# A change to a kernel

A Trainium2 kernel in Tile. Each change is traced through the code before it is run; then its result is given, and at the end why.

## The inputs

From the reference program:

~~~python
D_MODEL = 1024
BATCH = 1
SEQ = 512
DEPTH = 1
CHUNK = 64
Q_BLOCK = 128
NORM_EPS = 1e-5
POOL_WIDTH = D_MODEL // 2
POOL_WINDOWS = (2, 4, 8, 16)
POOL_GROUPS = len(POOL_WINDOWS)
POOL_GROUP_DIM = POOL_WIDTH // POOL_GROUPS
DIFF_HEADS = 4
DIFF_HEAD_DIM = 64
DIFF_V_DIM = 2 * DIFF_HEAD_DIM
DIFF_WIDTH = DIFF_HEADS * DIFF_V_DIM
QK_WIDTH = DIFF_HEADS * 2 * DIFF_HEAD_DIM
MIX_WIDTH = POOL_WIDTH + DIFF_WIDTH
IN_WIDTH = POOL_WIDTH + 2 * QK_WIDTH + DIFF_WIDTH
ROT_DIM = DIFF_HEAD_DIM // 4
ROPE_THETA = 500000.0
MEM_LEN = 256
X_HEADS = 4
X_HEAD_DIM = D_MODEL // X_HEADS
N_EXPERTS = 32
TOP_K = 4
D_EXPERT = D_MODEL
SWIGLU_ALPHA = 1.702
SWIGLU_LIMIT = 7.0
EXPERT_BLOCK = 128
HEAD_DIM = 64
RWKV_HEADS = 12
RWKV_WIDTH = RWKV_HEADS * HEAD_DIM
DECAY_LORA = 64
ICLR_LORA = 64
GATE_LORA = 128
ATTN_GROUPS = ((128, 1), (512, 4), (2048, 16))
HEADS_PER_GROUP = 4
ATTN_HEADS = HEADS_PER_GROUP * len(ATTN_GROUPS)
ATTN_WIDTH = ATTN_HEADS * HEAD_DIM
ATTN_BLOCK = 128
def setup_inputs(seed=0):
    out = dict(first_inputs(seed))
    for name, value in second_inputs(seed + 1).items():
        if name != "x":
            out[name + "_2"] = value
    return out
def setup_inputs(seed=0):
    import zlib
    import numpy as np
    out = dict(_drawn_inputs(seed))
    spreads = {}
    factors = {'lambda_k2': 5.774,
     'xattn_norm_g': 8.0,
     'mem_norm_g': 6.171,
     'b_gu': 32.221,
     'b_down': 35.615,
     'g_post_mix_2': 3.784,
     'w2_2': 8.0,
     'lnx_w_2': 4.282,
     'lnx_b_2': 8.0,
     'g_pre_ffn_2': 2.891,
     'g_post_ffn_2': 3.934,
     'ffn_norm_g': 4.378,
     'b_router': 6.622}
    for name, (base, spread) in spreads.items():
        noise = np.random.default_rng([zlib.crc32(name.encode()), seed]).standard_normal(out[name].shape)
        drawn = base * np.exp(spread * noise) if base else spread * noise
        out[name] = __import__('jax').numpy.asarray(drawn.astype(out[name].dtype))
    for name, factor in factors.items():
        out[name] = (out[name] * factor).astype(out[name].dtype)
    return out
~~~

## The kernel

This version passes the check below. Parts that the changes do not touch are left out, as marked.

~~~python
import math
from contextlib import ExitStack
import ml_dtypes
import numpy as np
import concourse.bass as bass
import concourse.tile as tile
from concourse import mybir
from concourse.masks import make_identity
F32 = mybir.dt.float32
F32R = mybir.dt.float32r
BF16 = mybir.dt.bfloat16
I32 = mybir.dt.int32
# ... lines 13 to 18 left out
S = 512
D = 1024
NT = 4
KD = 8
# ... lines 23 to 49 left out
NVEC = _o
# ... lines 51 to 55 left out
def _consts():
    parts = []
    off = 0
    def add(name, a):
# ... lines 60 to 63 left out
        parts.append(a)
    one = np.ones((128, 1), np.float32)
# ... lines 66 to 70 left out
    ang = np.arange(S, dtype=np.float32)[:, None] * inv2[None]
# ... lines 72 to 92 left out
def _masks():
# ... lines 94 to 96 left out
    for b in range(4):
        d = pb[b][:, None] - perm[None, :]
        parts.append(np.where((d >= 0) & (d <= 128), 0.0, NEG))
    d = pb[0][:, None] - pb[0][None, :]
    parts.append(np.where(d >= 0, 0.0, NEG))
    parts.append(np.where((d >= 0) & (d % 16 == 0), 0.0, NEG))
    return np.concatenate(parts, axis=1).astype(ml_dtypes.bfloat16)
CONST = _consts()
def pack(i):
# ... lines 106 to 109 left out
    o["mem"] = g["mem"][0]
    o["vecs"] = np.ascontiguousarray(np.concatenate([_cols(g[n]) for n, _ in _VECS], axis=1))
# ... lines 112 to 115 left out
    o["w_pin"] = _wT(w[:, :512])
    o["w_qkv"] = _wN(w[:, 512:])
    o["w_pool"] = np.ascontiguousarray(g["w_pool"][0].transpose(1, 0, 2)).reshape(128, 512)
# ... lines 119 to 142 left out
    o["w_gab"] = _wT(c(4864, 2048))
    o["w2"] = g["w2_2"][0]
    o["a2"] = g["a2_2"][0]
    o["g2"] = g["g2_2"][0]
    o["w_a"] = _wT(g["w_a_2"][0])
    o["w_b"] = _wT(g["w_b_2"][0], 512)
    o["w_out2"] = _wN(g["w_out_2"][0])
    w = g["w_ffn_in_2"][0].reshape(8, 128, 2, 22, 128)
    o["w_fi"] = np.ascontiguousarray(w.transpose(3, 2, 1, 0, 4)).reshape(44, 128, 1024)
    o["w_fo"] = _wN(g["w_ffn_out_2"][0])
    o["b_ada"] = g["b_ada_2"].reshape(1, 6144)
    o["consts"] = CONST
    o["masks"] = _masks()
    return o
class Fill:
    def __init__(self, *gens):
        self.gens, self.debt = list(gens), 0.0
    def add(self, gen):
        self.gens.append(gen)
    def __call__(self, us):
        self.debt += us
        while self.debt > 0 and self.gens:
            try:
                self.debt -= next(self.gens[0])
            except StopIteration:
                self.gens.pop(0)
        if not self.gens:
            self.debt = 0.0
    def flush(self):
        while self.gens:
            self(1e6)
        self.debt = 0.0
def run(gen):
    for _ in gen:
        pass
class K:
    def __init__(self, tc, I, out, ctx):
        self.tc, self.nc, self.I, self.out, self.ctx = tc, tc.nc, I, out, ctx
        self.const = ctx.enter_context(tc.tile_pool(name="const", bufs=1))
        self.res = ctx.enter_context(tc.tile_pool(name="res", bufs=1))
        self.vecs = self.const.tile([128, NVEC], F32, name="vecs")
        self.ident = self.const.tile([128, 128], F32, name="ident")
        self.ones = self.const.tile([128, 512], F32, name="ones")
        self.xres = self.res.tile([128, NT, D], F32, name="xres")
        self.psp = ctx.enter_context(tc.tile_pool(name="psp", bufs=8, space=PSUM))
        self.dp = ctx.enter_context(tc.tile_pool(name="dp", bufs=1, space=DRAM))
        self.bg = None
        self.later = []
        self.active = []
    def pool(self, c, name, **kw):
        return c.enter_context(self.tc.tile_pool(name=name, bufs=1, reuse_waits="tile", **kw))
    def pools(self, c, tag, t, raw, hl, wide=1024):
        self.b_t, self.b_raw, self.b_hl, self.wide = t, raw, hl, wide
        self.wp = self.pool(c, "wp" + tag)
        self.tp = self.pool(c, "tp" + tag)
        self.mp = self.pool(c, "mp" + tag)
    def t(self, name, dt=F32, n=512):
        return self.tp.tile([128, 512], dt, tag="t", name=name, bufs=self.b_t)[:, :n]
    def bank(self):
        return self.psp.tile([128, 512], F32, tag="ps", name="ps")
    def small(self, name, shape, dt=F32, bufs=2):
        return self.mp.tile(shape, dt, tag=name, name=name, bufs=bufs)
    def load_consts(self):
# ... lines 206 to 216 stand in the diff
        self.nc.scalar.dma_start(out=t, in_=self.I["consts"][:, o:o + w])
        return t
    def vec(self, name, j=0, n=1):
        o, w = VEC[name]
        return self.vecs[:, o + j:o + j + n]
    def weight(self, ap, n=None):
        nc = self.nc
        n = n or self.wide
        raw = self.wp.tile([128, self.wide], F32, tag="wraw", name="wraw", bufs=self.b_raw)
        nc.sync.dma_start(out=raw[:, :n], in_=ap)
        hi = self.wp.tile([128, self.wide], F32R, tag="whi", name="whi", bufs=self.b_hl)
        lo = self.wp.tile([128, self.wide], F32R, tag="wlo", name="wlo", bufs=self.b_hl)
        nc.scalar.copy(hi[:, :n], raw[:, :n])
        nc.vector.tensor_tensor(out=lo[:, :n], in0=raw[:, :n], in1=hi[:, :n], op=ALU.subtract)
        return hi, lo
    def weights(self, aps, n=None, ahead=1):
        q, i = [], 0
        for j in range(len(aps)):
            while i < len(aps) and i <= j + ahead:
                q.append(self.weight(aps[i], n))
                i += 1
            if self.bg is not None:
                self.bg(1.0)
            yield q.pop(0)
    def after(self, f):
        self.later.append(f)
    def run_later(self):
        fs, self.later = self.later, []
        for f in fs:
            f()
    def start(self, gen):
        self.active.append(gen)
        self.advance(gen)
    def advance(self, gen):
        try:
            next(gen)
        except StopIteration:
            self.active.remove(gen)
    def step(self):
        for gen in list(self.active):
            self.advance(gen)
    def drain(self):
        while self.active:
            self.step()
    def mm3(self, ps, a, b, first, last):
        nc = self.nc
        ah, al = a
        bh, bl = b
        nc.tensor.matmul(ps, ah, bh, start=first, stop=False)
        nc.tensor.matmul(ps, ah, bl, start=False, stop=False)
        nc.tensor.matmul(ps, al, bh, start=False, stop=last)
    def gemm_T(self, wchunks, x, kk, ntok, evac, width=128, ahead=1):
        j = 0
        n = kk * width
        for hi, lo in self.weights(wchunks, n, ahead):
            for f in range(width // 128):
                ps = self.bank()
                for k in range(kk):
                    c = slice(k * width + f * 128, k * width + f * 128 + 128)
                    self.mm3(ps[:, :ntok], (hi[:, c], lo[:, c]), (x[0](k), x[1](k)), k == 0, k == kk - 1)
                    if k % 2 == 1 and k < kk - 1:
                        yield 6 * ntok / 2400
                self.run_later()
                evac(j, ps[:, :ntok])
                j += 1
                yield 6 * ntok / 2400
    def gemm_N(self, wchunks, x, ntt, evac, n=512, kk=2, tail=1, ahead=1):
        nc = self.nc
        pss = [self.bank() for _ in range(ntt)]
        nch = len(wchunks)
        held = []
        def part(c, hi, lo, tt):
            ts = slice(tt * 128, tt * 128 + 128)
            for k in range(kk):
                g = c * kk + k
                ks = slice(k * n, k * n + n)
                self.mm3(pss[tt][:, :n], (x[0](g)[:, ts], x[1](g)[:, ts]), (hi[:, ks], lo[:, ks]),
                         g == 0, g == nch * kk - 1)
        for c, (hi, lo) in enumerate(self.weights(wchunks, kk * n, ahead)):
            if c < nch - tail:
# ... lines 297 to 299 left out
                self.run_later()
            else:
                held.append((c, hi, lo))
        for tt in range(ntt):
            for c, hi, lo in held:
                part(c, hi, lo, tt)
            self.run_later()
            self.step()
            evac(tt, pss[tt][:, :n])
# ... lines 309 to 322 left out
    def rstd(self, ss, eps):
        nc = self.nc
        r = self.small("rstd", [128, 1], F32, 8)
        nc.gpsimd.tensor_scalar(out=r, in0=ss[:, 0:1], scalar1=ss[:, 1:2], scalar2=1.0 / D, op0=ALU.add, op1=ALU.mult)
        nc.gpsimd.tensor_scalar_add(out=r, in0=r, scalar1=float(eps))
        nc.gpsimd.tensor_tensor(out=r, in0=r, in1=self.mhalf[:, 0:1], op=ALU.pow)
        return r
    def norm(self, xs, tt, eps, ev, ss=None):
        if ss is None:
            ss = self.sums()
            for hf in range(2):
                self.square(ss, hf, xs[hf])
        r = self.rstd(ss, eps)
        yield
        yield from self.turn([(xs, self.scale(r))], tt, ev)
    def scale(self, r):
        dg = self.t("dg", n=128)
        self.nc.vector.tensor_scalar_mul(out=dg, in0=self.ident, scalar1=r)
        return dg
    def turn(self, terms, tt, ev):
        pss = []
        for kq in range(2):
            ps = self.bank()
            for k in range(4):
                c = slice(k * 128, k * 128 + 128)
                for i, (xs, dg) in enumerate(terms):
                    self.nc.tensor.matmul(ps[:, c], xs[kq][:, c], dg, start=i == 0, stop=i == len(terms) - 1)
            pss.append(ps)
        yield
        yield from ev(tt, pss)
    def halves(self, pool, nt, tag="h"):
        hi = [pool.tile([128, 4, nt * 128], F32R, tag=tag, name="hh", bufs=4) for _ in range(2)]
        lo = [pool.tile([128, 4, nt * 128], F32R, tag=tag, name="hl", bufs=4) for _ in range(2)]
        return hi, lo, (lambda k: hi[k // 4][:, k % 4, :], lambda k: lo[k // 4][:, k % 4, :])
    def evac_norm(self, hi, lo, a, b=None):
        nc = self.nc
        def f(tt, pss):
            ts = slice(tt * 128, tt * 128 + 128)
            ks = []
            for kq, ps in enumerate(pss):
                t = self.t("nf").rearrange("p (k t) -> p k t", k=4)
                bc = lambda v: v[:, kq * 4:kq * 4 + 4].unsqueeze(2).to_broadcast([128, 4, 128])
                nc.vector.tensor_tensor(out=t, in0=ps.rearrange("p (k t) -> p k t", k=4), in1=bc(a), op=ALU.mult)
                if b is not None:
                    nc.gpsimd.tensor_tensor(out=t, in0=t, in1=bc(b), op=ALU.add)
                nc.scalar.copy(hi[kq][:, :, ts], t)
                ks.append(t)
            yield
            for kq, t in enumerate(ks):
                nc.vector.tensor_tensor(out=lo[kq][:, :, ts], in0=t, in1=hi[kq][:, :, ts], op=ALU.subtract)
        return f
    def x_half(self, tt, hf):
        return self.xres[:, tt, hf * 512:(hf + 1) * 512]
    def x_halves(self, tt):
        return [self.x_half(tt, hf) for hf in range(2)]
    def add_res(self, tt, ps, c0, n=512):
        x = self.xres[:, tt, c0:c0 + n]
        self.nc.vector.tensor_tensor(out=x, in0=x, in1=ps, op=ALU.add)
    def phase1(self):
        nc, tc, I = self.nc, self.tc, self.I
        p = self.mp
        mixh, mixl = {}, {}
        c1 = ExitStack()
        hp = self.pool(c1, "hA")
        invf = self.cst(p, "invf")
        rcnt = self.cst(hp, "rcnt")
        hi, lo, h = self.halves(hp, NT)
        ev = self.evac_norm(hi, lo, self.vec("attn_norm_g", 0, 8))
# ... lines 391 to 404 stand in the diff
            nc.scalar.copy(u[:, 16:], ps)
            cur = u
            lead = 16
            for st in range(g + 1):
                sh = 1 << st
                nx = hp.tile([128, 16 + S], F32, tag="pw", name="pw", bufs=2)
                lead = lead - sh
                nc.vector.tensor_tensor(out=nx[:, 16 - lead:], in0=cur[:, 16 - lead:],
                                        in1=cur[:, 16 - lead - sh:16 + S - sh], op=ALU.add)
                cur = nx
            w = 2 << g
            mx = self.t("pm")
            nc.vector.scalar_tensor_tensor(out=mx, in0=cur[:, 16:], scalar=1.0 / w, in1=u[:, 16:],
                                           op0=ALU.mult, op1=ALU.subtract)
            t16 = hp.tile([128, 16], F32, tag="pt", name="pt", bufs=2)
            nc.vector.tensor_tensor(out=t16, in0=cur[:, 16:32], in1=rcnt[:, g * 16:(g + 1) * 16], op=ALU.mult)
            nc.vector.tensor_tensor(out=mx[:, :16], in0=t16, in1=u[:, 16:32], op=ALU.subtract)
            def product():
                ps2 = self.bank()
                nc.tensor.matmul(ps2, wpool[:, g * 128:(g + 1) * 128], mx, start=True, stop=True)
# ... lines 425 to 431 stand in the diff
        nc.vector.tensor_copy(posf, pos)
        ang = p.tile([128, NT, 8], F32, name="ang")
        nc.vector.tensor_tensor(out=ang, in0=posf.unsqueeze(2).to_broadcast([128, NT, 8]),
                                in1=invf.unsqueeze(1).to_broadcast([128, NT, 8]), op=ALU.mult)
        cos, sin = self.sincos(p, ang, [128, NT, 8])
        def rope(x):
            for tt in range(NT):
                v = x[tt].rearrange("p (m d) -> p m d", m=8)
                x1, x2 = v[:, :, 0:8], v[:, :, 8:16]
                cb = cos[:, tt, :].unsqueeze(1).to_broadcast([128, 8, 8])
                sb = sin[:, tt, :].unsqueeze(1).to_broadcast([128, 8, 8])
                a = [p.tile([128, 8, 8], F32, tag=f"ro{i}", name=f"ro{i}", bufs=2) for i in range(4)]
                nc.vector.tensor_tensor(out=a[0], in0=x1, in1=cb, op=ALU.mult)
                nc.vector.tensor_tensor(out=a[1], in0=x2, in1=sb, op=ALU.mult)
                nc.vector.tensor_tensor(out=a[2], in0=x2, in1=cb, op=ALU.mult)
                nc.vector.tensor_tensor(out=a[3], in0=x1, in1=sb, op=ALU.mult)
                nc.vector.tensor_tensor(out=x1, in0=a[0], in1=a[1], op=ALU.subtract)
                nc.vector.tensor_tensor(out=x2, in0=a[2], in1=a[3], op=ALU.add)
        q, kk, v = ([self.t(n) for _ in range(NT)] for n in ("q", "kk", "v"))
        def qkv(j, dst):
            run(self.gemm_N([I["w_qkv"][j, c] for c in range(4)], h, NT, lambda tt, ps: nc.scalar.copy(dst[tt], ps)))
        qkv(0, q)
        qkv(1, kk)
        rope(q)
        qkv(2, v)
        rope(kk)
        memn = []
        for tt in range(2):
            ss = self.sums()
            memn.append([self.t("memn") for _ in range(2)])
            for hf in range(2):
                self.square(ss, hf, memt[tt][:, hf * 512:hf * 512 + 512])
            r = self.rstd(ss, 1e-5)
            for hf in range(2):
                nc.scalar.activation(out=memn[tt][hf], in_=memt[tt][:, hf * 512:hf * 512 + 512], func=AF.Copy, scale=r)
        c1.close()
        c2 = ExitStack()
        ap = self.pool(c2, "atA")
        at = lambda name, n=512: ap.tile([128, 512], F32, tag="at", name=name, bufs=16)[:, :n]
        mhi, mlo, m = self.halves(ap, 2, "m")
        qT, kT = [], []
        for t, dst, sc in ((q, qT, 0.125), (kk, kT, 1.0)):
            for hh in range(4):
                ps = self.bank()
                for tt in range(NT):
                    nc.tensor.transpose(ps[:, tt * 128:(tt + 1) * 128], t[tt][:, hh * 128:(hh + 1) * 128], self.ident)
                d = self.t("qkT")
                if sc != 1.0:
                    nc.scalar.mul(d, ps, sc)
                else:
                    nc.scalar.copy(d, ps)
                dst.append(d)
        ev = self.evac_norm(mhi, mlo, self.vec("mem_norm_g", 0, 8))
        for tt in range(2):
            self.start(self.turn([(memn[tt], self.ident)], tt, ev))
        self.drain()
        self.ckT = [self.t("ckT") for _ in range(4)]
        self.cv = [[self.t("cv") for _ in range(2)] for _ in range(2)]
        def kv():
            yield from self.gemm_T([I["w_ck"][j] for j in range(8)], m, KD, M,
                                   lambda j, ps: nc.scalar.copy(self.ckT[j // 2][:, (j % 2) * M:(j % 2) * M + M], ps))
            for j in range(2):
                yield from self.gemm_N([I["w_cv"][j, c] for c in range(4)], m, 2,
# ... lines 495 to 508 left out
        nc.tensor.matmul(psl[:, 0:1], self.ones[0:1, 0:128], nl, start=True, stop=True)
# ... lines 510 to 513 left out
        def scores(hh, qb):
            n = (qb + 1) * 128
            es, rs = [], []
            for m_ in range(2):
# ... lines 518 to 528 left out
                es.append(e)
                rs.append(sm)
# ... lines 531 to 536 left out
        def turned(avs):
            aT = []
            for kb in range(4):
# ... lines 540 to 544 left out
                aT.append(t)
            return aT
        def values(hh, aT):
            po = self.bank()
            ss = p.tile([128, NT], F32, tag="dss", name="dss", bufs=2)
            for qb in range(4):
                qs = slice(qb * 128, qb * 128 + 128)
# ... lines 552 to 554 left out
            for qb in range(4):
                qs = slice(qb * 128, qb * 128 + 128)
# ... lines 557 to 564 left out
        def out(hh, o):
            ps = self.bank()
            for qb in range(4):
                qs = slice(qb * 128, qb * 128 + 128)
# ... lines 569 to 572 left out
        ss = [self.sums() for _ in range(NT)]
# ... lines 574 to 576 left out
        fill = Fill(kv(), self.gemm_N([I["w_out"][0, c] for c in range(4)], mix, NT, first))
        prev = None
        for hh in range(5):
            avs = []
            for qb in range(4):
                if hh < 4:
                    avs.append(scores(hh, qb))
# ... lines 584 to 596 left out
        hp = self.pool(c3, "hB")
        hi, lo, h = self.halves(hp, NT)
# ... lines 599 to 603 left out
        run(self.gemm_N([I["w_out"][1, c] for c in range(4)], mix, NT, last, tail=3))
        self.drain()
# ... lines 606 to 630 left out
    def phase2(self, cx, ox, c3, h):
        nc, I = self.nc, self.I
# ... lines 633 to 642 left out
        qgen = self.gemm_T([I["w_cq"][j] for j in range(8)], h, KD, S, evac)
        q = Fill(qgen)
        def scores(hh):
            es = [self.t("ce") for _ in range(2)]
# ... lines 647 to 660 left out
        def turned(es):
            pT = []
            for mt in range(2):
# ... lines 664 to 669 left out
                pT.append(t)
# ... lines 671 to 680 left out
        co = Fill(self.gemm_N([I["w_co"][0, c] for c in range(4)], o, NT, lambda tt, ps: self.add_res(tt, ps, 0)))
# ... lines 682 to 696 left out
        run(self.gemm_N([I["w_co"][1, c] for c in range(4)], o, NT, lambda tt, ps: self.start(self.route(tt, ps)), tail=3))
        self.drain()
        cx.close()
        self.route_end()
    def route_begin(self):
        nc, I = self.nc, self.I
# ... lines 703 to 705 left out
        self.xg = [xp.tile([128, D], F32, name=f"xg{j}") for j in range(3)]
# ... lines 707 to 720 left out
        r["bd"] = p.tile([32, D], F32, name="bd")
        nc.scalar.dma_start(out=r["bd"], in_=I["b_down"])
        r["gb"] = [self.t("gb") for _ in range(2)]
# ... lines 724 to 729 left out
        self.h3d = self.dp.tile([S, D], F32, name="h3d")
# ... lines 731 to 735 left out
    def route(self, tt, ps):
# ... lines 737 to 745 left out
        xT = [self.t("rxT") for _ in range(2)]
# ... lines 747 to 757 left out
        for k in range(KD):
            nc.tensor.matmul(pl, xT[k // 4][:, (k % 4) * 128:(k % 4) * 128 + 128], r["wr"][:, k, :], start=k == 0, stop=k == KD - 1)
# ... lines 760 to 786 left out
        for t2 in range(tt):
            nc.tensor.matmul(pr, self.ones[:, 0:128], r["mask"][:, t2], start=False, stop=t2 == tt - 1)
# ... lines 789 to 819 left out
    def gather(self, e):
        self.nc.gpsimd.indirect_dma_start(
            out=self.xg[e % 3], out_offset=None, in_=self.h3d[:, :],
            in_offset=bass.IndirectOffsetOnAxis(ap=self.tok_i[:, e:e + 1], axis=0),
            bounds_check=S - 1, oob_is_err=False)
    def route_rest(self):
# ... lines 826 to 828 left out
        for tt in range(NT):
            nc.tensor.matmul(pc, self.ones[:, 0:128], r["mask"][:, tt], start=tt == 0, stop=tt == NT - 1)
        cmax = p.tile([128, 1], F32, name="cmax")
        nc.vector.tensor_reduce(out=cmax, in_=pc, axis=AX.X, op=ALU.max)
        nc.vector.tensor_copy(self.cmax_i, cmax)
        gd = p.tile([128, NT, E], F32, name="gd")
        G = r["V"][:, :, :, 1, :]
        ovm = p.tile([128, NT, 4], F32, name="ovm")
        nc.vector.tensor_scalar(out=ovm, in0=r["rk"], scalar1=127.5, scalar2=None, op0=ALU.is_gt)
        for tt in range(NT):
            nc.vector.tensor_reduce(out=gd[:, tt], in_=G[:, tt].rearrange("p k e -> p e k"), axis=AX.X, op=ALU.add)
        pt = self.bank()
        for tt in range(NT):
            nc.tensor.transpose(pt[0:E, tt * 128:(tt + 1) * 128], gd[:, tt], self.ident)
        gT = self.t("gT")[0:E]
        nc.scalar.copy(gT, pt[0:E])
        for tt in range(NT):
            nc.vector.tensor_tensor(out=G[:, tt], in0=G[:, tt], in1=ovm[:, tt].unsqueeze(2).to_broadcast([128, 4, E]), op=ALU.mult)
            nc.vector.tensor_reduce(out=self.gov[:, tt], in_=G[:, tt].rearrange("p k e -> p e k"), axis=AX.X, op=ALU.add)
        for tt in range(NT):
            for hf in range(2):
                ps = self.bank()
                nc.tensor.matmul(ps, gT[:, tt * 128:(tt + 1) * 128], r["bd"][:, hf * 512:hf * 512 + 512], start=True, stop=True)
                self.add_res(tt, ps, hf * 512)
        self.cr.close()
    def ada(self):
        nc, I = self.nc, self.I
        p = self.mp
        c2 = p.tile([128, KD], F32, name="c2")
        nc.scalar.dma_start(out=c2, in_=I["c2"])
        cs = p.tile([128, KD], F32, name="cs")
        nc.scalar.activation(out=cs, in_=c2, func=AF.Silu)
        self.mod = self.const.tile([128, 48], F32, name="mod")
        self.gg = [[self.const.tile([128, 512], F32, name=f"gg{a}{b}") for b in range(2)] for a in range(2)]
        return self.ada_steps(cs)
    def ada_steps(self, cs):
        nc, I = self.nc, self.I
        p = self.mp
        for cc in range(6):
            acc = p.tile([128, 1024], F32, tag="acc", name="acc", bufs=1)
            for k in range(KD):
                raw = p.tile([128, 1024], F32, tag="araw", name="araw", bufs=2)
                nc.sync.dma_start(out=raw, in_=I["w_ada"][cc, k])
                if k == 0:
                    nc.gpsimd.tensor_scalar_mul(out=acc, in0=raw, scalar1=cs[:, 0:1])
                else:
                    nc.scalar.mul(raw, raw, cs[:, k:k + 1])
                    nc.gpsimd.tensor_tensor(out=acc, in0=acc, in1=raw, op=ALU.add)
                yield 1.0
            ps = self.bank()
            for j in range(8):
                nc.tensor.matmul(ps[:, j:j + 1], acc[:, j * 128:(j + 1) * 128], self.ones[:, 0:1], start=True, stop=True)
            nc.vector.tensor_tensor(out=self.mod[:, cc * 8:(cc + 1) * 8], in0=ps[:, 0:8], in1=self.vec("b_ada_2", cc * 8, 8), op=ALU.add)
            if cc % 3 == 2:
                a = cc // 3
                for hf in range(2):
                    br = self.t("brow")[0:1]
                    c0 = cc * 1024 + hf * 512
                    nc.scalar.dma_start(out=br, in_=I["b_ada"][:, c0:c0 + 512])
                    ps = self.bank()
                    nc.tensor.matmul(ps, self.ones[:, 0:128], acc[:, hf * 512:hf * 512 + 512], start=True, stop=False)
                    nc.tensor.matmul(ps, self.ones[0:1, 0:128], br, start=False, stop=True)
                    gp = self.t("gp")
                    nc.scalar.dma_start(out=gp, in_=I["rows"][2 + a, hf * 512:(hf + 1) * 512].partition_broadcast(128))
                    nc.vector.tensor_tensor(out=self.gg[a][hf], in0=ps, in1=gp, op=ALU.mult)
            yield 1.0
# ... lines 895 to 901 stand in the diff
            self.route_rest()
    def overflow(self, cnt):
        nc, tc, I = self.nc, self.tc, self.I
        xd = self.dp.tile([KD, 128, S], F32, name="ovx")
        hd = self.dp.tile([KD, 128, S], F32, name="ovh")
        with tc.If(cnt > 128), ExitStack() as c:
            p = self.pool(c, "ov")
            new = lambda name: p.tile([128, 512], F32, tag="ov", name=name, bufs=13)
            for tt in range(NT):
                for b in range(2):
                    x, xT = new("ovr"), new("ovt")
                    nc.sync.dma_start(out=x, in_=self.h3d[tt * 128:(tt + 1) * 128, b * 512:b * 512 + 512])
                    ps = self.bank()
                    for k in range(4):
                        nc.tensor.transpose(ps[:, k * 128:(k + 1) * 128], x[:, k * 128:(k + 1) * 128], self.ident)
                    nc.scalar.copy(xT, ps)
                    nc.sync.dma_start(out=xd[b * 4:b * 4 + 4, :, tt * 128:(tt + 1) * 128].rearrange("k p t -> p k t"),
                                      in_=xT.rearrange("p (k t) -> p k t", k=4))
            with tc.For_i(0, E, 1) as e:
                g = p.tile([128, NT], F32, name="ovg")
                nc.vector.tensor_copy(g.unsqueeze(2), self.gov[:, :, bass.ds(e, 1)])
                def product(src, x, bias=None):
                    pss = [[self.bank() for _ in range(2)] for _ in range(NT)]
                    for k in range(KD):
                        xk = new("ovk")
                        nc.sync.dma_start(out=xk, in_=x[k])
                        for j in range(2):
                            w = new("ovw")
                            c = (k % 2) * 1024 + j * 512
                            nc.sync.dma_start(out=w, in_=src(k // 2)[:, c:c + 512])
                            for tt in range(NT):
                                nc.tensor.matmul(pss[tt][j], xk[:, tt * 128:(tt + 1) * 128], w, start=k == 0,
                                                 stop=bias is None and k == KD - 1)
                    for j in range(2 if bias is not None else 0):
                        br = new("ovb")[0:1]
                        nc.sync.dma_start(out=br, in_=I["b_gu"][bass.ds(e, 1), bias + j * 512:bias + j * 512 + 512])
                        for tt in range(NT):
                            nc.tensor.matmul(pss[tt][j], self.ones[0:1, 0:128], br, start=False, stop=True)
                    return pss
                for half in range(2):
                    pss = product(lambda c: I["w_gu"][bass.ds(e, 1), half, c].squeeze(0), xd, half * 1024)
                    hs = []
                    for tt in range(NT):
                        a, u, hb = new("ova"), new("ovu"), new("ovhb")
                        nc.vector.tensor_scalar_min(out=a, in0=pss[tt][0], scalar1=7.0)
                        nc.vector.tensor_scalar(out=u, in0=pss[tt][1], scalar1=7.0, scalar2=-7.0, op0=ALU.min, op1=ALU.max)
                        nc.scalar.activation(out=a, in_=a, func=AF.Silu, scale=1.702)
                        nc.vector.scalar_tensor_tensor(out=hb, in0=u, scalar=1.0, in1=a, op0=ALU.add, op1=ALU.mult)
                        hs.append(hb)
                    for k in range(4):
                        ps = self.bank()
                        for tt in range(NT):
                            nc.tensor.transpose(ps[:, tt * 128:(tt + 1) * 128], hs[tt][:, k * 128:(k + 1) * 128], self.ident)
                        hT = new("ovhT")
                        nc.scalar.mul(hT, ps, 1.0 / 1.702)
                        nc.sync.dma_start(out=hd[half * 4 + k], in_=hT)
                pss = product(lambda c: I["w_down"][bass.ds(e, 1), c].squeeze(0), hd)
                for tt in range(NT):
                    for j in range(2):
                        x = self.x_half(tt, j)
                        nc.vector.scalar_tensor_tensor(out=x, in0=pss[tt][j], scalar=g[:, tt:tt + 1], in1=x, op0=ALU.mult, op1=ALU.add)
    def moe_bias(self, xp):
        nc, I = self.nc, self.I
        bhl = xp.tile([64, 2 * D], F32R, name="bhl")
        for c in range(4):
            cs = slice(c * 512, c * 512 + 512)
# ... lines 968 to 979 left out
    def phase4(self):
        nc, tc, I = self.nc, self.tc, self.I
        p = self.mp
        def xT(e):
            x = self.xg[e % 3]
            hi = [self.t("xTh", F32R) for _ in range(2)]
            lo = [self.t("xTl", F32R) for _ in range(2)]
# ... lines 987 to 992 left out
        def product(pss, weights, x, last=False):
            for c, (hi, lo) in enumerate(weights):
                hi = hi.rearrange("p (k g c) -> p k g c", k=2, g=2)
                lo = lo.rearrange("p (k g c) -> p k g c", k=2, g=2)
                for k in range(2):
                    kk = 2 * c + k
                    xs = slice((kk % 4) * 128, (kk % 4) * 128 + 128)
                    a = (x[0][kk // 4][:, xs], x[1][kk // 4][:, xs])
                    for g, ps in enumerate(pss):
                        nc.tensor.matmul(ps, a[0], hi[:, k, g], start=kk == 0, stop=False)
                        nc.tensor.matmul(ps, a[0], lo[:, k, g], start=False, stop=False)
                    for g, ps in enumerate(pss):
                        nc.tensor.matmul(ps, a[1], hi[:, k, g], start=False, stop=last and kk == 7)
                self.step()
                if c == 1:
                    self.run_later()
        def gu(e, x, half):
            pss = [self.bank(), self.bank()]
            product(pss, self.weights([I["w_gu"][e, half, c] for c in range(4)]), x)
            for g, ps in enumerate(pss):
                self.bias_mm(ps, e, half * 1024 + g * 512)
            g_, u_, h = self.t("g_"), self.t("u_"), self.t("hb")
            nc.vector.tensor_scalar_min(out=g_, in0=pss[0], scalar1=7.0)
            nc.vector.tensor_scalar(out=u_, in0=pss[1], scalar1=7.0, scalar2=-7.0, op0=ALU.min, op1=ALU.max)
# ... lines 1017 to 1026 left out
        def down(e, hts, w=None):
            py = [self.bank(), self.bank()]
            w = w or self.weights([I["w_down"][e, c] for c in range(4)])
# ... lines 1030 to 1033 left out
            for g in range(2):
# ... lines 1035 to 1043 left out
                ys.append((hi, lo))
            return oneh, ys
        def to_tokens(ps, rows, tt, g, start=True):
# ... lines 1047 to 1060 left out
        def last_rows(rows):
            gb = [self.t("fgb") for _ in range(2)]
# ... lines 1063 to 1080 left out
        for e in range(E):
            hA = gu(e, xs[e], 0)
            if e == 0:
                cnt = nc.values_load(self.cmax_i[0:1, 0:1], min_val=0, max_val=S)
# ... lines 1085 to 1092 left out
            if e > 0:
# ... lines 1094 to 1096 left out
                rows.append(down(e - 1, ht))
# ... lines 1098 to 1100 left out
        w = self.weights([I["w_down"][E - 1, c] for c in range(4)], ahead=2)
        first = next(w)
        self.drain()
# ... lines 1104 to 1108 left out
        next(g)
        rows.append(down(E - 1, last, again()))
        run(g)
# ... lines 1112 to 1116 left out
    def mod_cols(self, gname, shift, scale):
        nc = self.nc
        a = self.small("modA", [128, KD], F32, 2)
# ... lines 1120 to 1122 left out
    def combine(self, ev):
# ... lines 1124 to 1127 left out
        def chain(tt):
            pin = self.tc.keep_in_program_order
            for i in range(2):
                pin(nc.gpsimd.tensor_scalar(out=m[:, tt, i:i + 1], in0=s[:, tt, i, 0:1], scalar1=s[:, tt, i, 1:2], scalar2=1.0 / D,
# ... lines 1132 to 1137 left out
        for tt in range(NT):
            self.start(chain(tt))
        self.drain()
        nc.gpsimd.tensor_tensor(out=r[:, :, 0], in0=m[:, :, 0], in1=self.mhalf, op=ALU.pow)
        return r
    def rwkv_prep(self, h, sp, fill):
        nc, tc, I = self.nc, self.tc, self.I
# ... lines 1145 to 1160 left out
        nc.scalar.dma_start(out=wa2[0:64], in_=I["w2"])
# ... lines 1162 to 1184 left out
        gemm = Fill(self.gemm_T([I["w_sh"][j] for j in range(20)], h, KD, S, shift_evac))
# ... lines 1186 to 1190 left out
        def take(f):
            used.append(f)
# ... lines 1193 to 1200 left out
        def lora(q):
            fs = slice(q * 128, q * 128 + 128)
# ... lines 1203 to 1241 left out
        def operands(q, kk):
# ... lines 1243 to 1257 left out
            for h2 in range(2):
                r = slice(64 * h2, 64 * h2 + 64)
# ... lines 1260 to 1287 left out
        def products(q, AR, BK):
# ... lines 1289 to 1293 left out
            for h2 in range(2):
                own = slice(64 * h2, 64 * h2 + 64)
                oth = slice(64 - 64 * h2, 128 - 64 * h2)
                nc.gpsimd.tensor_copy(AM4[own, :, h2], AR4[own, :, 0, :])
                for b in range(2):
# ... lines 1299 to 1304 left out
                    cs = slice(b * 4, b * 4 + 4)
                    bc = lambda m, r: m[r].unsqueeze(1).to_broadcast([m[r].shape[0], 4, 64])
                    nc.vector.tensor_tensor(out=MR4[:, cs, h2], in0=p4[:, :, 1, :], in1=bc(incl, slice(0, 128)), op=ALU.mult)
                    nc.vector.tensor_tensor(out=AM4[oth, cs, h2], in0=p4[oth, :, 0, :], in1=bc(strict, oth), op=ALU.mult)
                    nc.vector.tensor_tensor(out=NT3[own, cs], in0=p4[own, :, 0, :], in1=bc(strict, own), op=ALU.mult)
            for h2 in range(2):
                own = slice(64 * h2, 64 * h2 + 64)
# ... lines 1312 to 1339 left out
    def rwkv_inverse(self, sp):
# ... lines 1341 to 1380 left out
        def both(a, x):
            ps = self.bank()
            for h2 in range(2):
                own = slice(64 * h2, 64 * h2 + 64)
                for c in range(8):
                    cs = slice(c * 64, c * 64 + 64)
# ... lines 1387 to 1391 left out
        for q in range(7):
# ... lines 1393 to 1403 left out
            if q + 2 < 6:
                nxt.append(load(q + 2))
            prev = (Uq, w)
            yield 3.0
    def rwkv_chain(self, sp):
# ... lines 1409 to 1424 left out
        heads = [(hd, hd // 2, slice(64 * (hd % 2), 64 * (hd % 2) + 64), slice(hd // 2 * 64, hd // 2 * 64 + 64),
                  slice(hd * 64, hd * 64 + 64)) for hd in range(12)]
        nxt = load(0)
        for c in range(8):
# ... lines 1429 to 1436 left out
            for hd, q, own, qs, hs in heads:
                nc.tensor.matmul(psR[own, qs], AM[:, hs], X[:, hs], start=True, stop=True)
# ... lines 1439 to 1445 left out
            for hd, q, own, qs, hs in heads:
# ... lines 1447 to 1451 left out
            if c < 7:
                psN = self.bank()
                for hd, q, own, qs, hs in heads:
                    nc.tensor.matmul(psN[own, qs], BK[:, hs], X[:, hs], start=True, stop=True)
                nc.vector.tensor_tensor(out=S1, in0=pd, in1=psN[:, :384].rearrange("p (q t) -> p q t", q=6), op=ALU.add)
            psY = self.bank()
            for hd, q, own, qs, hs in heads:
                o = psY[own, qs]
                nc.tensor.matmul(o, S0[own, q, :], R[own, q, :], start=True, stop=False)
                nc.tensor.matmul(o, X[:, hs], MR[:, hs], start=False, stop=True)
            half, cc = c // 4, c % 4
            for d in range(3):
                if cc == 0:
                    self.Y[half, d] = self.t("Y")
                y = self.Y[half, d].rearrange("p (q t) -> p q t", q=2)
                nc.scalar.copy(y[:, :, cc * 64:cc * 64 + 64], psY[:, d * 128:d * 128 + 128].rearrange("p (q t) -> p q t", q=2))
            yield c, 0.3
    def rwkv_out(self, half):
        nc = self.nc
        hs = slice(half * 256, half * 256 + 256)
        ld = []
        for d in range(3):
            g, bv = self.t("og"), self.t("obv")
            for t, src in ((g, self.dG), (bv, self.dBV)):
                nc.sync.dma_start(out=t.rearrange("p (q t) -> p q t", q=2), in_=src[2 * d:2 * d + 2, :, hs].rearrange("q p t -> p q t"))
            Y = self.Y[half, d]
# ... lines 1478 to 1482 left out
            ld.append((g, bv, sq, Y))
            yield 1.0
        ps = self.bank()
# ... lines 1486 to 1491 left out
        for d in range(3):
# ... lines 1493 to 1495 left out
            for j in range(2):
                q, js = 2 * d + j, slice(j * 256, j * 256 + 256)
# ... lines 1498 to 1501 left out
    def attn_qk(self, h, qp, sp):
        nc, I = self.nc, self.I
# ... lines 1504 to 1521 left out
        return self.gemm_T([I["w_qk2"][j] for j in range(12)], h, KD, S, evac)
    def attn_v(self, h):
        nc, I = self.nc, self.I
        self.dVv = self.dp.tile([S, 768], F32, name="dVv")
# ... lines 1526 to 1531 left out
        yield from self.gemm_N([I["w_v2a"][0, c] for c in range(4)], h, NT, v_evac(0, 512), ahead=0)
        yield from self.gemm_N([I["w_v2b"][0, c] for c in range(2)], h, NT, v_evac(512, 256), n=256, kk=4, ahead=0)
    def attn(self, sp, ap):
# ... lines 1535 to 1539 left out
        for b in range(4):
# ... lines 1541 to 1543 left out
            v.append(vt)
        self.ao = ([], [])
        yield 2.0
        def scores(j, b):
            s1, s2 = self.bank(), self.bank()
            bs = slice(b * 128, b * 128 + 128)
            def score(o, hd, ks):
                r = slice((hd % 2) * 64, (hd % 2) * 64 + 64)
                nc.tensor.matmul(o, self.qkT[hd // 2][r, bs], self.qkT[6 + hd // 2][r, ks], start=True, stop=True)
            score(s1, j, slice(0, 512))
# ... lines 1554 to 1577 left out
        def values(j, pT):
# ... lines 1579 to 1583 left out
            for g in range(2):
                hd = 4 * (g + 1) + j
                for b in range(4):
                    bs = slice(b * 128, b * 128 + 128)
                    nc.tensor.matmul(o[:, bs], v[b][:, hd * 64:hd * 64 + 64], pT[4 + g][:, bs], start=False, stop=g == 1 and b == 3)
            if j % 2 == 1:
# ... lines 1590 to 1594 left out
                self.ao[0].append(hi)
                self.ao[1].append(lo)
        s1, s2, pe = [], [], {}
        def step(j, b):
            if s2:
                jb, *a = s2.pop()
                pe.setdefault(jb, []).append(weigh(*a))
            if s1:
                jb, *a = s1.pop()
                s2.append((jb, *exps(*a)))
            if b < 4 and j < 4:
                s1.append((j, *scores(j, b)))
        step(0, 0)
        yield 1.6
        for j in range(4):
# ... lines 1610 to 1617 left out
            for kt in range(6):
                pT.append(turned(pe[j], kt))
# ... lines 1620 to 1628 left out
    def post_norm(self, tt, y0, ps, gg, ss, out=None):
# ... lines 1630 to 1641 left out
    def stage_p(self):
        nc, tc, I = self.nc, self.tc, self.I
# ... lines 1644 to 1648 left out
        hp = self.pool(ch, "hP", side="right")
        hi, lo, h = self.halves(hp, NT)
        a, b = self.mod_cols("g_pre_mix_2", 0, 1)
        r = self.combine(self.evac_norm(hi, lo, a, b))
        vgen = Fill(self.attn_v(h))
# ... lines 1654 to 1656 left out
        for tt in range(NT):
# ... lines 1658 to 1660 left out
        with ExitStack() as c2:
# ... lines 1662 to 1667 left out
            gates = self.gemm_T([I["w_gab"][j] for j in range(16)], h, KD, S, gevac, ahead=2)
            f = Fill(self.attn_qk(h, qp, sp), gates)
# ... lines 1670 to 1674 left out
            self.run_later()
# ... lines 1676 to 1682 left out
        with ExitStack() as c2:
            sp = self.pool(c2, "spC")
            cm, ca = ExitStack(), ExitStack()
            def rest():
                yield from gates
                self.run_later()
# ... lines 1689 to 1691 left out
            f, fo = Fill(rest()), Fill()
# ... lines 1693 to 1710 left out
        with ExitStack() as c2:
# ... lines 1712 to 1714 left out
            run(self.gemm_T([I["w_b"][0], I["w_b"][1]], ao, 2, S, bevac, 512))
            ym = [[yp.tile([128, 512], F32R, tag="ym", name="ym", bufs=12) for _ in range(6)] for _ in range(2)]
            for q in range(6):
                for half in range(2):
                    hs = slice(half * 256, half * 256 + 256)
                    self.split(ym[0][q][:, hs], ym[1][q][:, hs], self.Y[half, q // 2][:, (q % 2) * 256:(q % 2) * 256 + 256])
# ... lines 1721 to 1728 left out
            run(self.gemm_T([I["w_a"][j] for j in range(8)], (lambda k: ym[0][k], lambda k: ym[1][k]), 6, S, aevac))
            cy.close()
            ca.close()
            ys, ss = {}, [self.sums() for _ in range(NT)]
# ... lines 1733 to 1735 left out
            run(self.gemm_N([I["w_out2"][0, k] for k in range(4)], m, NT, first))
            cf = ExitStack()
            hp = self.pool(cf, "hF", side="right")
            hi, lo, h = self.halves(hp, NT)
# ... lines 1740 to 1744 left out
            run(self.gemm_N([I["w_out2"][1, k] for k in range(4)], m, NT, lambda tt, ps: self.start(last(tt, ps)), tail=4))
            self.drain()
        c.close()
        return cf, h
    def stage_f(self, cf, h):
        nc, I = self.nc, self.I
        with ExitStack() as c:
# ... lines 1752 to 1754 left out
            def evac(j, ps):
                if j % 2 == 0:
                    t = ap.tile([128, 512], F32, name=f"act{j // 2}")
                    nc.scalar.activation(out=t, in_=ps, func=AF.Silu)
                    act.append(t)
                else:
                    nc.vector.tensor_tensor(out=act[-1], in0=act[-1], in1=ps, op=ALU.mult)
            run(self.gemm_T([I["w_fi"][j] for j in range(44)], h, KD, S, evac))
            cf.close()
            ys, ss = {}, [self.sums() for _ in range(NT)]
# ... lines 1765 to 1773 left out
            for j in range(2):
# ... lines 1775 to 1780 left out
                run(self.gemm_N([I["w_fo"][j, k] for k in range(11)], x, NT, last, tail=2 if j else 1))
            self.drain()
# ... lines 1783 to 1789 left out
def kernel(**inputs):
# ... lines 1791 to 1793 left out
    arrays, I = {}, {}
# ... lines 1795 to 1797 left out
        I[name] = nc.dram_tensor("in_" + name, a.shape, mybir.dt.from_np(a.dtype), kind="ExternalInput").ap()
    out = nc.dram_tensor("out_0", (S, D), F32, kind="ExternalOutput").ap()
# ... lines 1800 to 1802 left out
    return r.results[0]["out_0"].reshape(1, S, D)
~~~

## The check

Each version is built for the chip and then run in the instruction-level simulator with its race detector on. The run must end, and the outputs must be finite and agree with the reference within bounds. A version can fail by a data race, a semaphore race, a deadlock, NaN or inf, wrong values, a read of memory that it has not written, or a refusal by the build. The simulator fills memory that was never written with NaN and refuses most reads of bytes that still belong to an earlier tile. Tile gives a tile its slot at its first write; tiles of one tag take their slots in the order in which the code first writes them, while other ready work may be reordered; a deadlock over slots is found when the kernel is built.

## Change 1, to the kernel above

~~~diff
--- before.py
+++ after.py
@@ -206,11 +206,15 @@
         nc = self.nc
         for tt in range(NT):
             nc.sync.dma_start(out=self.xres[:, tt, :], in_=self.I["x"][tt * 128:(tt + 1) * 128, :])
-        nc.scalar.dma_start(out=self.vecs, in_=self.I["vecs"])
+            if tt == 0:
+                nc.scalar.dma_start(out=self.vecs, in_=self.I["vecs"])
+        nc.vector.memset(self.ones, 1.0)
         make_identity(nc, self.ident)
-        nc.vector.memset(self.ones, 1.0)
         self.mhalf = self.const.tile([128, NT], F32, name="mhalf")
         nc.gpsimd.memset(self.mhalf, -0.5)
+        ps = self.bank()
+        for _ in range(8):
+            nc.tensor.matmul(ps, self.ones[:, 0:128], self.ones, start=True, stop=True)
     def cst(self, pool, name):
         o, w = CF[name]
         t = pool.tile([128, w], F32, name="c_" + name)
@@ -391,14 +395,7 @@
         for tt in range(NT):
             self.start(self.norm(self.x_halves(tt), tt, 1e-5, ev))
             self.step()
-        self.drain()
-        memt = []
-        for tt in range(2):
-            t = hp.tile([128, D], F32, name=f"mem{tt}")
-            nc.scalar.dma_start(out=t, in_=I["mem"][tt * 128:(tt + 1) * 128, :])
-            memt.append(t)
         wpool = self.t("wpool")
-        nc.scalar.dma_start(out=wpool, in_=I["w_pool"])
         def pool_evac(g, ps):
             u = hp.tile([128, 16 + S], F32, tag="pu", name="pu", bufs=2)
             nc.gpsimd.memset(u[:, :16], 0.0)
@@ -425,7 +422,32 @@
                 mixh[g], mixl[g] = self.t("mixh", F32R), self.t("mixl", F32R)
                 self.split(mixh[g], mixl[g], ps2, self.vec("pool_scale", g))
             self.after(product)
-        run(self.gemm_T([I["w_pin"][j] for j in range(4)], h, KD, S, pool_evac))
+        def early():
+            ws = self.weights([I["w_pin"][j] for j in range(4)], ahead=2)
+            for jj in (0, 2):
+                w2 = [next(ws), next(ws)]
+                if jj == 0:
+                    nc.scalar.dma_start(out=wpool, in_=I["w_pool"])
+                pss = [self.bank(), self.bank()]
+                for half in range(2):
+                    hs = slice(half * 256, half * 256 + 256)
+                    for j in range(2):
+                        wh, wl = w2[j]
+                        for k in range(KD):
+                            c = slice(k * 128, k * 128 + 128)
+                            self.mm3(pss[j][:, hs], (wh[:, c], wl[:, c]), (h[0](k)[:, hs], h[1](k)[:, hs]), k == 0, k == KD - 1)
+                        if half == 0:
+                            self.run_later()
+                    self.drain()
+                for j in range(2):
+                    pool_evac(jj + j, pss[j])
+        early()
+        self.bg = Fill(self.ada())
+        memt = []
+        for tt in range(2):
+            t = hp.tile([128, D], F32, name=f"mem{tt}")
+            nc.scalar.dma_start(out=t, in_=I["mem"][tt * 128:(tt + 1) * 128, :])
+            memt.append(t)
         pos = p.tile([128, NT], I32, name="pos")
         nc.scalar.dma_start(out=pos, in_=I["pos"])
         posf = p.tile([128, NT], F32, name="posf")
@@ -895,7 +917,6 @@
     def stage_a(self):
         with ExitStack() as c:
             self.pools(c, "A", 28, 4, 3)
-            self.bg = Fill(self.ada())
             self.phase2(*self.phase1())
             self.bg.flush()
             self.bg = None
~~~

### Trace

1. The diff, hunk by hunk.
 - `load_consts`: the `vecs` DMA moves into the x loop at `tt == 0`. The `ones` memset moves ahead of `make_identity`. Eight fp32 matmuls write one new bank (tag "ps"), which nothing reads.
 - `phase1`, norm loop: `self.drain()` goes. The `mem` DMAs (tiles `mem0` and `mem1` in `hp`) and the `wpool` DMA move later.
 - `early()` replaces `gemm_T` over `w_pin`: weights taken in pairs with `ahead=2` (tags whi, wlo, wraw), two banks per pair, each written in two 256-column halves.
 - `self.bg = Fill(self.ada())` moves from `stage_a` to after `early()`.

2. Warm-up matmuls. Operands are `self.ones[:, 0:128]` and `self.ones`, both fp32 SBUF, with output [128,512] fp32, exactly one 2 KiB bank. Is `ones` written first? The line `nc.vector.memset(self.ones, 1.0)` stands above them, so Tile has the read-after-write. Each matmul has `start=True`, so nothing accumulates. The bank's next owner is written first by TensorE, whose matmuls complete in program order as the Trainium skill's PSUM page states. Its own `start=True` overwrites there. Legal and harmless.

3. `vecs` is still loaded whole, at the first trip, before any `self.vec(...)`. Closed.

4. Is `h` complete where `early` reads it, now that the drain is gone? Resumes of `norm`:
 - The first runs the squares and `rstd`.
 - The second runs `scale` and the `turn` matmuls.
 - The third runs the hi copies.
 - The fourth runs the lo subtraction and ends.

 Each trip of the loop does `start` plus `step`:
 - After tt=0, n0 has had 2 resumes.
 - After tt=1, n0 has 3 and n1 has 2.
 - After tt=2, n0 is finished, n1 has 3 and n2 has 2.
 - After tt=3, n1 is finished, n2 has 3 and n3 has 2.

 Half 0 reads `[:, 0:256]`, the columns of tt 0 and 1, and both hi and lo of those are written. `self.drain()` stands after the j loop of half 0, so n2 and n3 are written before half 1 reads 256:512. At jj=2 all is done. No unwritten read.

5. Does the second half's `start` spoil the first half in the same bank? The `mm3` calls for `pss[j][:, 0:256]` run k = 0..7 to the end, then the other j in its own bank, and only then comes the `start` for columns 256:512. The PSUM page says `first_mm` clears the bits of the whole bank but not the data. The first group takes no further matmul, so its finished sums stay. Had the halves been interleaved over k, they would have been lost; they are not. `pool_evac` then reads the full `pss[j]`, 512 columns, all written.

6. Banks. When `early` begins, n3 holds 2 (its evacuation is pending) and n2's were read by its third resume. `pss` adds 2. The drain takes no new bank, because n2 and n3 are past `turn`. At jj=2 `run_later` runs product 0 and product 1, one bank each, beside the 2 of `pss`. The count stays below 8.

7. Weight slots, the sharpest question: `self.pools(c, "A", 28, 4, 3)` gives whi and wlo 3 slots each and wraw 4. `w2 = [next(ws), next(ws)]`: the first `next` has j=0 and loads weights 0, 1, 2; the second has j=1 and loads weight 3. The fourth `whi` is thus written in the code before any matmul reads weight 0. Can that become a cycle?
 - The copy into whi 3 needs whi 0 released.
 - whi 0's last reader is the half 1, j=0 matmul of jj=0.
 - That matmul needs weight 0, the hi and lo columns of tt 2 and 3, and bank `pss[0]`. None of these needs whi 3 or wlo 3.
 - A slot is taken at the first write and other ready work may pass it, so the ACT copies of n3's hi and the DVE subtractions can be placed ahead of the blocked copy and subtraction.
 - Weight 3's raw is the fourth of 4 wraw slots, so its DMA does not block either.
 - Within whi, no later write is needed before whi 0 is released; the next is `w_qkv`'s.

 So the wait is one-way: weight 3 is simply converted late, and jj=2 uses it after. It would hang if the program order of ACT or of DVE were kept rigidly, which the rules given for slots do not do.

8. `wpool`: its DMA is issued at jj=0, ahead of the first `pool_evac`. The first product runs at jj=2's `run_later`. Written before read.

9. Deferred products. At jj=2, half 0, j=0 both queued products run; those of g=2 and g=3 remain in `later`. Who runs them? `gemm_N` of `qkv(0, q)` calls `self.run_later()` at c=0. Two banks beside its four is 6 of 8. `mixh[2]` and `mixh[3]` exist well before `w_out`. Each `product` closes over its own call's `g` and `mx`, so no late binding.

10. "pu" and "pw" have 2 buffers. `pool_evac(0)` finishes with `u` inside itself (the last read is `in1=u[:, 16:32]`), and `product` reads only `mx`. Two calls in a row are safe.

11. `mem` tiles: written after `early`, read by `square` and the activation in the `memn` loop, before `c1.close()`. Closed.

12. `ada` later. `self.bg` is None during `early`, from `__init__`, so `weights` skips it. `ada` makes `mod` and `gg` in `const`, and `c2` and `cs` in `mp`, now with `hA` open. `ang` and `posf` are already taken from `mp` with `hA` open, so lazily added tiles in an outer pool are nothing new. The steps yield 6 × 9 = 54 times. The printed weight calls after it are 12 (qkv) + 8 + 8 + 8 (w_out) + 8 (cq) + 8 (co) = 52, so the last two yields fall to `self.bg.flush()` after `phase2`, still inside the pools. `mod` and `gg` are complete before the later stages.

13. Tag "t" with 28 slots. The cc=2 end (resume 27) now lands at 12 + 8 + 4 + 3, the third chunk of the second `w_cv`, instead of the first. Named live tiles there, with only the mix tiles of the four pool groups counted: v 4, mix 8, qT and kT at the most 8, ckT 4, cv 2, together 26. One `brow` and one `gp` make 28, and the next pair reuses them after the matmul and the multiply. By then some qT and kT should be spent. Lines 510 to 576 are left out, so other "t" users there cannot be counted; this is the residual doubt. At the late flush `phase2` has ended and few such tiles remain.

14. Bank use of `ada`'s moved ends: resume 18 falls in ck, 36 in the second `w_out`, 45 at the first `w_co` weight. Each needs one bank for a moment, with at most four held by a `gemm_N`. Nothing exceeds eight on the printed lines.

15. Weighing. The riskiest new access is half 0 reading `h` without the full drain; the step schedule leaves n0 and n1 finished, and `self.drain()` before half 1 closes the rest. The whi fourth load is the nearest thing to a deadlock and resolves through reordering. Shifted `ada` timing leaves a small slot risk in unseen lines. The forecast is a pass, with deadlock as the second possibility.

Verdict before the run: it passes the check (chance of passing: 85 in 100).

### Result

The version passed the check.

## Why change 1 passed

A near version read memory that it had not written, or went out of bounds:

~~~text
RuntimeError: Attempt to read data for sbuf tensor wpool_217 (id: 43) accessed memory that's uninitialized
~~~

From that version to this one:

~~~diff
--- before.py
+++ after.py
@@ -427,4 +427,6 @@
             for jj in (0, 2):
                 w2 = [next(ws), next(ws)]
+                if jj == 0:
+                    nc.scalar.dma_start(out=wpool, in_=I["w_pool"])
                 pss = [self.bank(), self.bank()]
                 for half in range(2):
@@ -447,5 +449,4 @@
             nc.scalar.dma_start(out=t, in_=I["mem"][tt * 128:(tt + 1) * 128, :])
             memt.append(t)
-        nc.scalar.dma_start(out=wpool, in_=I["w_pool"])
         pos = p.tile([128, NT], I32, name="pos")
         nc.scalar.dma_start(out=pos, in_=I["pos"])
~~~

The easiest place to break is `wpool`. The old DMA stood before the `w_pin` product; this change removes it and runs `pool_evac` inside `early()`. `pool_evac` queues `product`, which reads `wpool[:, g * 128:(g + 1) * 128]`. The two products queued at `jj == 0` run inside `early()`, at the `self.run_later()` of `jj == 2`, half 0, j = 0. So `wpool` must be written before that point. The added `nc.scalar.dma_start(out=wpool, in_=I["w_pool"])` under `if jj == 0` does so.

The near version issued that DMA after `early()`, below the `mem` loads. Its message names `wpool_217` as uninitialized, and the differing lines move only this DMA. The first reader is likely the `product` for g = 0; the message names the tensor, not the instruction. The deciding rule is the checker's refusal of a read before any write. Tile orders a read only after writes that the code has already made.

The removed `self.drain()` is covered too: half 0 reads the columns of tt 0 and 1, both finished, and the drain after half 0 completes tt 2 and 3 before half 1.

On a chip. No chip run of this version is shown, and a pass in the simulator leaves that open.

The trace in hindsight. The forecast was right. Step 8 decides it: the DMA at `jj == 0` precedes the first product at `jj == 2`. Step 15 ranks half 0's read of `h` as riskiest instead, though the near version failed at `wpool`.



The recount agrees: n0 and n1 have four resumes, n2 three, n3 two; 54 yields against 52 printed weight calls; resume 27 at the third chunk of the second `w_cv`.

Step 13 left other "t" users open because lines are left out; step 7 relied on other work passing the blocked `whi` write. The pass settles that the build found no slot deadlock and that values agree in the simulator. How near either came to its limit is not shown.

To carry over. When a change moves a load below code that queues deferred closures, find the first `run_later` that runs them and check that the load of every tile they read is written in the code before it.
